# A change to a kernel

A Trainium2 kernel in Tile. Each change is traced through the code before it is run; then its result is given, and at the end why.

## The inputs

From the reference program:

~~~python
D_MODEL = 1024
BATCH = 1
SEQ = 256
DEPTH = 2
CHUNK = 64
Q_BLOCK = 128
ROPE_THETA = 10000.0
RMS_EPS = 1e-6
D_FF = 2816
DA_HEADS = 4
DA_HEAD_DIM = 64
DA_V_DIM = 2 * DA_HEAD_DIM
DA_WIDTH = DA_HEADS * DA_V_DIM
ML_HEADS = 4
ML_QK_DIM = 64
ML_V_DIM = 128
ML_WIDTH = ML_HEADS * ML_V_DIM
ML_CONV = 4
ML_QK_COLS = 2 * ML_HEADS * ML_QK_DIM
MIX_WIDTH = DA_WIDTH + ML_WIDTH
COLS = (DA_HEADS * 2 * DA_HEAD_DIM, DA_HEADS * 2 * DA_HEAD_DIM, DA_WIDTH,
        ML_QK_COLS, ML_WIDTH, ML_WIDTH, 2 * ML_HEADS)
SPLIT_IDX = tuple(int(s) for s in np.cumsum(COLS)[:-1])
IN_COLS = int(sum(COLS))
kernel_name = 'hybrid_diffattn_mlstm_macaron'
_drawn_inputs = setup_inputs
def setup_inputs(seed: int = 0) -> dict:
    key = jax.random.key(seed)
    ks = jax.random.split(key, 13)
    f32 = jnp.float32
    x = jax.random.normal(ks[0], (BATCH, SEQ, D_MODEL), f32)
    ffn_w_in = jax.random.normal(ks[1], (DEPTH, 2, D_MODEL, 2 * D_FF), f32) * D_MODEL ** -0.5
    ffn_w_out = jax.random.normal(ks[2], (DEPTH, 2, D_FF, D_MODEL), f32) * D_FF ** -0.5
    norm_gains = 1.0 + 0.05 * jax.random.normal(ks[3], (DEPTH, 6, D_MODEL), f32)
    mix_w_in = jax.random.normal(ks[4], (DEPTH, D_MODEL, IN_COLS), f32) * D_MODEL ** -0.5
    mix_w_out = jax.random.normal(ks[5], (DEPTH, MIX_WIDTH, D_MODEL), f32) * MIX_WIDTH ** -0.5
    da_lambda = 0.1 * jax.random.normal(ks[6], (DEPTH, 4, DA_HEAD_DIM), f32)
    da_subln_g = 1.0 + 0.05 * jax.random.normal(ks[7], (DEPTH, DA_V_DIM), f32)
    ml_conv_w = jax.random.normal(ks[8], (DEPTH, ML_CONV, ML_QK_COLS), f32) * ML_CONV ** -0.5
    ml_conv_b = 0.01 * jax.random.normal(ks[9], (DEPTH, ML_QK_COLS), f32)
    ml_gate_b = jnp.concatenate([
        0.1 * jax.random.normal(ks[10], (DEPTH, ML_HEADS), f32),
        jax.random.uniform(ks[11], (DEPTH, ML_HEADS), f32, minval=3.0, maxval=6.0)], axis=-1)
    ml_norm_g = 1.0 + 0.05 * jax.random.normal(ks[12], (DEPTH, ML_V_DIM), f32)
    return {'x': x, 'ffn_w_in': ffn_w_in, 'ffn_w_out': ffn_w_out, 'norm_gains': norm_gains,
            'mix_w_in': mix_w_in, 'mix_w_out': mix_w_out, 'da_lambda': da_lambda,
            'da_subln_g': da_subln_g, 'ml_conv_w': ml_conv_w, 'ml_conv_b': ml_conv_b,
            'ml_gate_b': ml_gate_b, 'ml_norm_g': ml_norm_g}
def setup_inputs(seed=0):
    import zlib
    import numpy as np
    out = dict(_drawn_inputs(seed))
    spreads = {}
    factors = {'ml_conv_b': 7.249}
    for name, (base, spread) in spreads.items():
        noise = np.random.default_rng([zlib.crc32(name.encode()), seed]).standard_normal(out[name].shape)
        drawn = base * np.exp(spread * noise) if base else spread * noise
        out[name] = __import__('jax').numpy.asarray(drawn.astype(out[name].dtype))
    for name, factor in factors.items():
        out[name] = (out[name] * factor).astype(out[name].dtype)
    return out
~~~

## The kernel

This version passes the check below. Parts that the changes do not touch are left out, as marked.

~~~python
import contextlib
import math
import numpy as np
import concourse.bass as bass
from concourse import mybir
F32 = mybir.dt.float32
F32R = mybir.dt.float32r
AF = mybir.ActivationFunctionType
ALU = mybir.AluOpType
AX = mybir.AxisListType
PSUM = bass.MemoryType.PSUM
P = 128
D = 1024
S = 256
NT = S // P
L = 2
DFF = 2816
NC_FF = DFF // 256
KT = D // P
CH = P
EPS = 1e-6
BIG = -1.0e30
DEFER = 3
AHEAD = 2
AT = (0, 2, 6, 6, 7, 22, 24, 24, 24, 24, 36, 31, 24, 38, 34, 40, 40, 52, 52, 57, 61, 60, 61, 67, 67, 69, 71, 78, 74, 74, 78, 84)
FIRST = """W5 T000 T001 A000 A001 B000 B001 W1 T002 T003 H00 L00 A002 A003 B002 B003 W1 M000 H01 L01
# ... lines 27 to 29 left out
SCRATCH = 1024
FILL = 896
CFILL = 384
PIECES_FFN = 3 * NC_FF
MIX_GROUPS = (1536, 0, 512, 2048, 1024, 2560)
PIECES_MIX = 2 * len(MIX_GROUPS) + 4
PIECES_LAYER = 2 * PIECES_FFN + PIECES_MIX
C1 = (("wg", (L, KT, 8)), ("rope", (2, NT, 64)), ("convw", (L, 4, 4)), ("convb", (L, 4)),
      ("gda", (L,)), ("gml", (L,)), ("gateb", (L, 8)))
def _lam_init(l):
    return 0.8 - 0.6 * math.exp(-0.3 * l)
def _pack(inp):
# ... lines 42 to 47 left out
    def ffn(at, l, f):
        a = w_in[l, f].reshape(2, 4, P, 2, NC_FF, 256)
        a = a.transpose(4, 0, 2, 1, 3, 5).reshape(NC_FF, 2, P, 2048)
        b = w_out[l, f].reshape(NC_FF, 2, P, D).transpose(0, 2, 1, 3).reshape(NC_FF, P, 2048)
        order = [a[0, 0], a[0, 1]]
        for c in range(1, NC_FF):
            order += [a[c, 0], a[c, 1], b[c - 1]]
        for piece in order + [b[NC_FF - 1]]:
            w[at] = piece
            at += 1
    for l in range(L):
        at = l * PIECES_LAYER
        ffn(at, l, 0)
        at += PIECES_FFN
        for n, lo in enumerate(MIX_GROUPS):
            a = m_in[l][:, lo:lo + 512].reshape(2, 4, P, 512).transpose(0, 2, 1, 3)
            w[at + 2 * n:at + 2 * n + 2] = a.reshape(2, P, 2048)
# ... lines 65 to 78 left out
    inv = (f32(10000.0) ** (-np.arange(0, 64, 2, dtype=f32) / f32(64))).astype(f32)
    ang = np.arange(S, dtype=f32)[:, None] * inv[None, :]
    cos, sin = np.cos(ang).astype(f32), np.sin(ang).astype(f32)
    rope = np.stack([np.concatenate([cos, cos], 1), np.concatenate([-sin, sin], 1)])
    s = np.arange(P)[:, None]
    j = np.arange(P)[None, :]
    mask = np.where((s // CH == j // CH) & (s <= j), 0.0, BIG).astype(f32)
    first = (np.arange(S) % CH == 0)
    scan = np.stack([np.where(first, 0.0, 1.0), np.where(first, BIG, 0.0)]).astype(f32)
    def everywhere(v):
        return np.broadcast_to(np.asarray(v).reshape(1, -1), (P, np.asarray(v).size))
# ... lines 90 to 102 left out
class _Trunk:
    def __init__(self, tc, a, out, pools):
        self.tc, self.nc, self.a, self.out = tc, tc.nc, a, out
        self.const, self.wr, self.wl, self.wh, self.tr, self.k2, self.k4, self.ded, self.hp, self.sm, self.ps = pools
        self.piece_at = 0
        self.n = 0
        self.turns = []
        self.halves = 0
        self.lend = True
    def name(self, s):
        self.n += 1
        return f"{s}_{self.n}"
    TAGS = {"kwn": ("kwn", 2), "aT0": ("aT0", 1), "aT1": ("aT1", 1)}
    for _n in ("nat", "ra", "rb", "rv", "tmp", "y", "so", "xg"):
        TAGS[_n] = ("ev", 5)
    def t2(self, nm, shape=(P, 512), dt=F32):
        tag, bufs = self.TAGS.get(nm, ("k2", 4))
        return self.k2.tile(list(shape), dt, tag=tag, bufs=bufs, name=self.name(nm))
    def t4(self, nm, shape):
        return self.k4.tile(list(shape), F32, tag="k4", name=self.name(nm))
    def small(self, nm, shape, bufs=None):
        return self.sm.tile(list(shape), F32, tag=nm, name=self.name(nm))
    def junk_tile(self, n=512):
        return self.k2.tile([P, n], mybir.dt.bfloat16, tag="junk", bufs=2, name=self.name("junk"))
    def bank(self, tag, shape=(P, 512)):
        return self.ps.tile(list(shape), F32, tag=tag, name=self.name(tag))
    def bank_pin(self, shape=(P, 512)):
        return self.ps.tile(list(shape), F32, tag="pin", bufs=2, name=self.name("pin"))
    def bank_tr(self, shape=(P, 512)):
        return self.ps.tile(list(shape), F32, tag="ptr", bufs=2, name=self.name("ptr"))
    def bank_bk(self, shape=(P, 512)):
        return self.ps.tile(list(shape), F32, tag="bk", bufs=4, name=self.name("bk"))
    def constants(self):
        t = self.const.tile([P, P + L * 3 * KT], F32, name="c_0")
        self.nc.scalar.dma_start(t, self.a["c0"])
        self.ident, self.gpre = t[:, 0:P], t[:, P:]
    def constants_mix(self):
        nc, a = self.nc, self.a
        c1 = self.const.tile([P, sum(math.prod(v) for _, v in C1)], F32, name="c_1")
        self.after(nc.sync.dma_start(c1, a["c1"]), [self.load])
        at = 0
        for name, shape in C1:
            n = math.prod(shape)
            dims = " ".join("abc"[:len(shape)])
            v = c1[:, at:at + n].rearrange(f"p ({dims}) -> p {dims}", **dict(zip("abc", shape)))
            setattr(self, name, v)
            at += n
        self.scan = self.const.tile([100, 2, S], F32, name="c_scan")
        self.after(nc.sync.dma_start(self.scan.rearrange("p a b -> p (a b)"), a["scan"]), [self.load])
        for l in range(L):
            nc.gpsimd.tensor_scalar(self.gda[:, l:l + 1], self.gda[:, l:l + 1], 1.0 - _lam_init(l), None, op0=ALU.mult)
        nc.gpsimd.tensor_scalar(self.gml, self.gml, 0.5, None, op0=ALU.mult)
        self.wgc = self.const.tile([P, L, KT, 16], F32R, name="c_wgc")
        ia = nc.scalar.activation(self.wgc[:, :, :, 0:8], self.wg, AF.Copy)
        iv = nc.vector.tensor_tensor(self.wgc[:, :, :, 8:16], self.wg, self.wgc[:, :, :, 0:8].bitcast(F32), op=ALU.subtract)
        self.fold = self.const.tile([16, 8], F32, name="c_fold")
        self.after(nc.vector.tensor_tensor(self.fold, self.ident[0:16, 0:8], self.ident[0:16, 8:16], op=ALU.add), [iv])
        mraw = self.t2("mraw", (P, P))
        self.after(nc.sync.dma_start(mraw, a["mask"]), [self.load])
        self.mask = self.const.tile([P, P], F32R, name="c_mask")
        self.identr = self.const.tile([P, P], F32R, name="c_identr")
        nc.scalar.activation(self.mask, mraw, AF.Copy)
        self.after(nc.scalar.activation(self.identr, self.ident, AF.Copy), [ia])
        lamv = self.t2("lamv", (P, L, 4, 64))
        self.after(nc.sync.dma_start(lamv.rearrange("p l a b -> p l (a b)"), a["lam"].partition_broadcast(P)), [self.load])
        prod = self.t2("lamp", (P, L, 2, 64))
        nc.vector.tensor_tensor(prod, lamv[:, :, 0::2, :], lamv[:, :, 1::2, :], op=ALU.mult)
        sums = self.const.tile([P, L, 2], F32, name="c_lams")
        nc.vector.tensor_reduce(sums, prod, axis=AX.X, op=ALU.add)
        self.lamsum = sums
        self.neglam = self.const.tile([P, L], F32, name="c_neglam")
        self.g2 = self.ded.tile([P, NT, 2, 4, 32], F32, name="g2")
        nc.gpsimd.memset(self.g2, 0.0)
        self.hot = self.const.tile([100, 4], F32, name="c_hot")
        ih = nc.vector.tensor_reduce(self.hot, self.ident[0:100].rearrange("p (a b) -> p b a", a=4)[:, 0:4, :], axis=AX.X,
                                     op=ALU.add)
        self.after(ih, [iv])
        self.ul = self.ded.tile([100, S], F32R, name="ul")
        nc.gpsimd.memset(self.ul.bitcast(F32), 0.0)
        for p in (64, 96):
            nc.gpsimd.memset(self.ul[p:p + 4].bitcast(F32), 1.0)
        self.md = self.ded.tile([100, NT, 4, P], F32R, name="md")
        nc.gpsimd.memset(self.md.bitcast(F32), 0.0)
        for t in range(NT):
            i = nc.scalar.activation(self.md[0:36, t], self.hot[0:36].unsqueeze(2).broadcast_to([36, 4, P]), AF.Copy)
            self.after(i, [ia])
        self.hotp = self.const.tile([36, 2, P], F32R, name="c_hotp")
        self.after(nc.vector.tensor_copy(self.hotp.rearrange("p a (b d) -> p (a b) d", b=2),
                                         self.hot[0:36].unsqueeze(2).broadcast_to([36, 4, 64])), [iv])
        self.qk = self.ded.tile([P, 4, S], F32, name="qk")
        self.qd = self.ded.tile([P, 2, CH], F32, name="qd")
        self.vx = self.ded.tile([P, NT, 4, P + 1], F32, name="vx")
        self.wt = self.ded.tile([P, NT, 2, 2, P], F32, name="wt")
        nc.gpsimd.memset(self.vx, 1.0)
        self.xpad = self.ded.tile([P, 4, S + 3], F32, name="xpad")
        nc.gpsimd.memset(self.xpad[:, :, 0:3], 0.0)
    def after(self, ins, others):
        for o in others:
            self.tc.add_manual_dep(ins.ins, o.ins.name, mybir.DependencyInfo(
                mybir.DependencyClass.NoSync, mybir.DependencyReason.DATA), reason="turn")
    def table(self, name, last=None):
        self.loaded = self.nc.scalar.preload_act_table_set(name)
        self.after(self.loaded, self.users + ([last] if last else []))
        self.users = []
    def func(self, *args, **kw):
        i = self.nc.scalar.activation(*args, **kw)
        self.after(i, [self.loaded])
        self.users.append(i)
        return i
    def piece(self):
        parts = self.begin_piece()
        return [parts(), parts()]
    def begin_piece(self):
        nc, i = self.nc, self.piece_at
        self.piece_at += 1
        raw = self.raw_tile(i)
        self.load = nc.sync.dma_start(raw.rearrange("p a b -> p (a b)"), self.a["w"][i])
        js = iter(range(2))
        def part():
            j = next(js)
            lo, hi = self.half_tiles(i, j)
            ia = nc.scalar.activation(hi, raw[:, j], AF.Copy)
            iv = nc.vector.tensor_tensor(lo, raw[:, j], hi.bitcast(F32), op=ALU.subtract)
            for oa, ov in self.turns.pop(0) if self.turns else ():
                self.after(ia, [oa] if oa else [])
                self.after(iv, [ov] if ov else [])
            return hi, lo
        return part
    def half_tiles(self, i, j):
        pools = (self.k4, "k4", self.k4, "k4") if self.lend and self.halves % 10 in (2, 5, 8) else (self.wl, "wl", self.wh, "wh")
        self.halves += 1
        return [pools[n].tile([P, 1024], F32R, tag=pools[n + 1], name=f"{nm}_{i}_{j}") for n, nm in ((0, "wl"), (2, "wh"))]
    def raw_tile(self, i):
        return self.wr.tile([P, 2, 1024], F32, tag="wr", name=f"wr_{i}")
    def start(self):
        nc, a = self.nc, self.a
        sp, act = nc.sync, nc.scalar
        def load_x(q, t, hf, c=slice(0, 512)):
            q.dma_start(self.x[t][:, hf * 512 + c.start:hf * 512 + c.stop], a["x"][t, hf][:, c])
        def load_w(q, i, k, n=1):
            if k == 0:
                self.early[i] = self.raw_tile(i)
            q.dma_start(self.early[i].rearrange("p a b -> p (a b)")[:, k * 512:(k + n) * 512].rearrange("p (k c) -> p k c", k=n),
                        a["w"][i].rearrange("a b -> (a b)").rearrange("(k p c) -> p k c", k=4, p=P)[:, k:k + n])
        self.constants()
        load_x(sp, 0, 0, slice(0, 256))
        load_x(sp, 0, 0, slice(256, 512))
        load_w(act, 0, 0)
        load_w(sp, 0, 1)
# ... lines 252 to 260 left out
    def first_chunk(self, pins, xT):
        nc = self.nc
        ptr, th, tl, hi, lo = {}, {}, {}, {}, {}
        def T(t, hf, k):
            if k % 2 == 0:
                bank = (self.bank_pin if hf else self.bank_bk)((P, 4, P)) if k else self.bank_tr((P, 4, P))
                for j in range(k, k + 2):
                    ptr[t, hf, j] = bank[:, j, :]
            if k == 0:
                th[t, hf] = self.tr.tile([P, 4, P], F32R, tag="th", name=self.name("th"))
                tl[t, hf] = self.tr.tile([P, 4, P], F32R, tag="tl", name=self.name("tl"))
                xT[t].append((th[t, hf], tl[t, hf]))
            at = (4 * hf + k) * P
            nc.tensor.transpose(ptr[t, hf, k], self.x[t][:, at:at + P], self.ident)
        def gain(hf, k):
            return self.gpre[:, 4 * hf + k:4 * hf + k + 1]
        def A(t, hf, k):
            nc.scalar.activation(th[t, hf][:, k], ptr[t, hf, k], AF.Copy, scale=gain(hf, k))
        def B(t, hf, k):
            nc.vector.scalar_tensor_tensor(tl[t, hf][:, k], ptr[t, hf, k], gain(hf, k), th[t, hf][:, k].bitcast(F32),
                                           op0=ALU.mult, op1=ALU.subtract)
        def raw(i, k):
            return self.early[i].rearrange("p a b -> p (a b)")[:, k * 512:(k + 1) * 512]
        def H(i, k):
            if k % 2 == 0:
                lo[i, k // 2], hi[i, k // 2] = self.half_tiles(i, k // 2)
            self.cast = nc.scalar.activation(self.cols({k // 2: (hi[i, k // 2], lo[i, k // 2])}, k)[0], raw(i, k), AF.Copy)
        def L(i, k):
            wh, wl = self.cols({k // 2: (hi[i, k // 2], lo[i, k // 2])}, k)
            self.split = nc.vector.tensor_tensor(wl, raw(i, k), wh.bitcast(F32), op=ALU.subtract)
        def M(t, i, k):
            wh, wl = self.cols({k // 2: (hi[i, k // 2], lo[i, k // 2])}, k)
            xh, xl = th[t, i][:, k], tl[t, i][:, k]
            start, stop = (i, k) == (0, 0), (i, k) == (1, 3)
            nc.tensor.matmul(pins[t], xh, wh, start=start, stop=False)
            nc.tensor.matmul(pins[t], xl, wh, start=False, stop=False)
            nc.tensor.matmul(pins[t], xh, wl, start=False, stop=stop)
        ops = dict(T=T, A=A, B=B, H=H, L=L, M=M, W=self.warm)
        for step in FIRST.split():
            ops[step[0]](*(int(c) for c in step[1:]))
    def warm(self, n):
        bank = self.bank_bk()
        for _ in range(n):
            self.nc.tensor.matmul(bank, self.zero[:, 0:P], self.zero, start=True, stop=True)
    @staticmethod
    def cols(piece, k):
        c = slice((k % 2) * 512, (k % 2) * 512 + 512)
        hi, lo = piece[k // 2]
        return hi[:, c], lo[:, c]
    def mm3(self, ps, xh, xl, wh, wl, start, stop):
        mm = self.nc.tensor.matmul
        mm(ps, xh, wh, start=start, stop=False)
        mm(ps, xh, wl, start=False, stop=False)
        mm(ps, xl, wh, start=False, stop=stop)
    def rsqrt(self, ss, width=1):
        r = self.small(f"rs{width}", (P, width))
        self.nc.gpsimd.tensor_tensor(r, ss, self.half[:, :width], op=ALU.pow)
        return r
    def prenorm(self, t, gi):
        return [self.prenorm_half(t, gi, hf) for hf in range(2)]
    def prenorm_half(self, t, gi, hf):
        nc, x = self.nc, self.x[t]
        ptr = self.bank_tr((P, 4, P))
        for k in range(4):
            nc.tensor.transpose(ptr[:, k, :], x[:, (4 * hf + k) * P:(4 * hf + k + 1) * P], self.ident)
        xg = self.t2("xg", (P, 4, P))
        th = self.tr.tile([P, 4, P], F32R, tag="th", name=self.name("th"))
        tl = self.tr.tile([P, 4, P], F32R, tag="tl", name=self.name("tl"))
# ... lines 329 to 331 left out
        iv = nc.vector.tensor_tensor(tl, xg, th.bitcast(F32), op=ALU.subtract)
        self.last = (ia, iv)
        return th, tl
    def square(self, t, hf, ss):
        return self.nc.scalar.activation(self.junk_tile(), self.x[t][:, hf * 512:hf * 512 + 512], AF.Square,
                                         scale=1.0 / 32, accum_out=ss[:, hf:hf + 1])
    def rstd(self, t):
        ss = self.small("ss", (P, 2))
        for hf in range(2):
            self.square(t, hf, ss)
        return self.rsqrt_sum(ss, EPS)
    def rsqrt_sum(self, ss, eps):
        s1 = self.small("s1", (P, 1))
        self.nc.vector.scalar_tensor_tensor(s1, ss[:, 0:1], eps, ss[:, 1:2], op0=ALU.add, op1=ALU.add)
        return self.rsqrt(s1)
    def load_gpost(self, gi):
        g = self.const.tile([P, D], F32, tag="gpost", bufs=1, name=self.name("gpost"))
        self.after(self.nc.sync.dma_start(g, self.a["gpost"][gi].partition_broadcast(P)), [self.load])
        return g
    def postnorm(self, t, po, g, half, store=False):
        nc, x = self.nc, self.x[t]
        ss = self.small("ssp", (P, 2))
        tmp = [self.t2("tmp") for _ in range(2)]
        def square(hf):
            return nc.scalar.activation(self.junk_tile(), po[hf], AF.Square, scale=1.0 / (16 if half else 32),
                                        accum_out=ss[:, hf:hf + 1])
        def scaled(hf):
            nc.vector.tensor_tensor(tmp[hf], po[hf], g[:, hf * 512:hf * 512 + 512], op=ALU.mult)
        square(0)
        scaled(0)
        ia = square(1)
        r = self.rsqrt_sum(ss, EPS * (4 if half else 1))
        scaled(1)
        for lo, n in ((0, 512), (512, 256), (768, 256)) if store else ((0, 512), (512, 512)):
            c, k = slice(lo, lo + n), slice(lo % 512, lo % 512 + n)
            iv = nc.vector.scalar_tensor_tensor(x[:, c], tmp[lo // 512][:, k], r, x[:, c], op0=ALU.mult, op1=ALU.add)
            if store:
                (nc.scalar if lo == 512 else nc.sync).dma_start(self.out[t][:, c], x[:, c])
        return ia, iv
    def run(self, phases):
        xT, r, last = [], [], []
        def enter(t, ph):
            xT.append(self.prenorm(t, ph))
            last.append(self.last)
        region = contextlib.ExitStack()
        post = []
        for ph in range(phases):
            half = ph % 3 != 1
            now = (xT, r)
            seen = 0
            self.turns = [[], [], [], [], last[:1], post] if ph else []
            for step in (self.ffn if half else self.mixer)(now, ph):
                if step == "second":
                    enter(1, ph)
                    r.append(self.rstd(1))
                    self.turns = [last[1:]] * 6
                elif step == "running":
                    region.close()
                elif step == "middle":
                    if ph == 0:
                        self.constants_mix()
                elif step == "ending":
                    region.enter_context(self.tc.manual_schedule(engines={mybir.EngineType.PE}))
                elif step == "next":
                    if ph + 1 < phases:
                        xT, r, last = [], [], []
                        enter(0, ph + 1)
                else:
                    post = [self.postnorm(seen, step[1], step[2], half, ph + 1 == phases)]
                    seen += 1
                    if seen == NT and ph + 1 < phases:
                        r.append(self.rstd(0))
        region.close()
    def ffn_hidden(self, pin, r):
        nc = self.nc
        sil = self.t2("sil", (P, 256))
        self.func(sil, pin[:, 0:256], AF.Silu, scale=r)
        h = self.t2("h", (P, 256))
        nc.vector.scalar_tensor_tensor(h, pin[:, 256:512], r, sil, op0=ALU.mult, op1=ALU.mult)
        return h
    def ffn_split(self, h):
        nc = self.nc
        ptr = self.bank_tr((P, 2, P))
        for k in range(2):
            nc.tensor.transpose(ptr[:, k, :], h[:, k * P:(k + 1) * P], self.ident)
        hh = self.hp.tile([P, 2, P], F32R, tag="hh", name=self.name("hh"))
        hl = self.hp.tile([P, 2, P], F32R, tag="hl", name=self.name("hl"))
        nc.scalar.activation(hh, ptr, AF.Copy)
        nc.vector.tensor_tensor(hl, ptr, hh.bitcast(F32), op=ALU.subtract)
        return hh, hl
    def ffn_evac(self, pin, r):
        return self.ffn_split(self.ffn_hidden(pin, r))
    def ffn(self, pre, gi_post):
        xT, r = pre
        def in_piece(t, kh, pin, w):
            xh, xl = xT[t][kh]
            for k in range(4):
                self.mm3(pin, xh[:, k, :], xl[:, k, :], *self.cols(w, k),
                         start=kh == 0 and k == 0, stop=kh == 1 and k == 3)
        def out_part(c, t, h, wo):
            hh, hl = h[t]
            for hf in range(2):
                for k in range(2):
                    self.mm3(po[t][hf], hh[:, k, :], hl[:, k, :], *self.cols(wo, 2 * k + hf),
                             start=c == 0 and k == 0, stop=c == NC_FF - 1 and k == 1)
        po, pend = None, []
        if not xT:
            xT += [[], []]
            pins = [self.bank_bk() for _ in range(NT)]
            self.piece_at = 2
            with self.tc.manual_schedule(engines={mybir.EngineType.PE, mybir.EngineType.Activation, mybir.EngineType.DVE}):
                self.first_chunk(pins, xT)
            self.turns = [[(self.cast, self.split)]]
            for t in range(NT):
                ss = self.small("ss", (P, 2))
                for hf in range(2):
                    self.after(self.square(t, hf, ss), [self.cast])
                r.append(self.rsqrt_sum(ss, EPS))
            h = [self.ffn_evac(pins[t], r[t]) for t in range(NT)]
            begin = 1
        else:
            w0 = [self.piece(), self.piece()]
            w1 = [self.piece()]
            pa, pa1 = self.bank_pin(), self.bank_pin()
            in_piece(0, 0, pa, w0[0])
            in_piece(0, 1, pa, w0[1])
            ha = self.ffn_hidden(pa, r[0])
            yield "second"
            in_piece(0, 0, pa1, w1[0])
            ha = self.ffn_split(ha)
            pb = self.bank_pin()
            in_piece(1, 0, pb, w0[0])
            in_piece(1, 1, pb, w0[1])
            yield "running"
            w1.append(self.piece())
            in_piece(0, 1, pa1, w1[1])
            hb = self.ffn_evac(pb, r[1])
            pend = [(0, [ha, hb], self.piece())]
            pb1 = self.bank_pin()
            ha1 = self.ffn_evac(pa1, r[0])
            in_piece(1, 0, pb1, w1[0])
            in_piece(1, 1, pb1, w1[1])
            po = [[self.bank_bk() for _ in range(2)] for _ in range(NT)]
            for t in range(NT):
                out_part(0, t, *pend[0][1:])
            pend = []
            h = [ha1, self.ffn_evac(pb1, r[1])]
            begin = 2
        for c in range(begin, NC_FF):
            ws = [self.piece(), self.piece()]
            pend.append((c - 1, h, self.piece()))
            if c == 3:
                g = self.load_gpost(gi_post)
                yield "middle"
            pins = [self.bank_pin() for _ in range(NT)]
            for kh in range(2):
                for t in range(NT):
                    in_piece(t, kh, pins[t], ws[kh])
            if c == NC_FF - 1:
                break
            h = [self.ffn_evac(pins[t], r[t]) for t in range(NT)]
            if len(pend) == DEFER - 1 or po is None:
                if po is None:
                    po = [[self.bank_bk() for _ in range(2)] for _ in range(NT)]
                cc, hc, wo = pend.pop(0)
                for t in range(NT):
                    out_part(cc, t, hc, wo)
        yield "ending"
        h = [self.ffn_evac(pins[0], r[0]), None]
        pend.append((c, h, self.piece()))
        out_part(pend[0][0], 0, *pend[0][1:])
        h[1] = self.ffn_evac(pins[1], r[1])
        for p in pend[1:]:
            out_part(p[0], 0, *p[1:])
        yield "done", po[0], g
        for p in pend[:-1]:
            out_part(p[0], 1, *p[1:])
        yield "next"
        out_part(pend[-1][0], 1, *pend[-1][1:])
        yield "done", po[1], g
    def mixer(self, pre, gi_post):
        m = _Mixer(self, pre, gi_post // 3)
        ws = [self.piece(), self.piece()]
        self.lend = False
        ws1 = [self.piece()]
        pins, pins1 = [self.bank_pin()], [self.bank_pin()]
        m.part(0, 0, pins[0], ws[0])
        m.part(0, 1, pins[0], ws[1])
        m.gate_part(0)
        m.conv_input(0, pins[0])
        yield "second"
        m.part(0, 0, pins1[0], ws1[0])
        m.conv_input_t(0)
        pins.append(self.bank_pin())
        ws1.append(self.piece())
        m.gate_part(1)
        gpost = []
        m.traverse(self, pins[1], ws, pins1, ws1, lambda: gpost.append(self.load_gpost(gi_post)))
        gpost = gpost[0]
        self.lend = True
        ws = [self.piece() for _ in range(4)]
        po = [[self.bank_bk() for _ in range(2)] for _ in range(NT)]
        def outp(t, part, hf):
            for k in range(4):
                yh, yl = m.yT[t][part]
                self.mm3(po[t][hf], yh[:, k, :], yl[:, k, :], *self.cols(ws[2 * part + k // 2], 2 * (k % 2) + hf),
                         start=part == 0 and k == 0, stop=part == 1 and k == 3)
        outp(0, 0, 0)
        m.outputs_ml(0)
        outp(0, 0, 1)
        outp(0, 1, 0)
        m.outputs_ml(1)
        outp(0, 1, 1)
        yield "done", po[0], gpost
        outp(1, 0, 0)
        outp(1, 0, 1)
        yield "next"
        outp(1, 1, 0)
        outp(1, 1, 1)
        yield "done", po[1], gpost
    def lambdas(self):
        nc = self.nc
        self.func(self.lamsum, self.lamsum, AF.Exp)
        for i in range(L):
            n = self.neglam[:, i:i + 1]
            nc.vector.tensor_tensor(n, self.lamsum[:, i, 1:2], self.lamsum[:, i, 0:1], op=ALU.subtract)
            nc.vector.tensor_scalar(n, n, -_lam_init(i), None, op0=ALU.add)
class _Mixer:
    def __init__(self, tr, pre, l):
        self.tr, self.l = tr, l
        self.xT, self.r = pre
        self.yT = [[None, None] for _ in range(NT)]
        self.conved = None
        self.rot, self.qkT, self.so, self.p = [], [], [], {}
        self.aT, self.lsum, self.hn, self.y = [None] * NT, [None] * NT, [None] * NT, [None] * NT
        nc = tr.nc
        self.T, self.mm, self.act = nc.tensor.transpose, nc.tensor.matmul, nc.scalar.activation
        self.stt, self.tt = nc.vector.scalar_tensor_tensor, nc.vector.tensor_tensor
        self.ts = nc.vector.tensor_scalar
    def traverse(self, tr, pin, ws, pins1, ws1, load_gpost):
        steps = [(lambda k=k: self.part_step(1, k // 4, k % 4, pin, ws[k // 4])) for k in range(8)]
        late = {8: [lambda: self.conv_input(1, pin)]}
        def group(evac, pieces, pins, order=((0, 0), (0, 1), (1, 0), (1, 1))):
            for kh, t in order:
                for k in range(4):
                    steps.append(lambda t=t, kh=kh, k=k: self.part_step(t, kh, k, pins(t), pieces[kh]))
                if kh == 1:
                    late.setdefault(len(steps), []).append(lambda t=t: evac(pins(t), t))
        def new_bank():
            banks = {}
            def get(t):
                if t not in banks:
                    banks[t] = tr.bank_pin()
                return banks[t]
            return get
        b1 = {0: pins1[0]}
        def pin1(t):
            if t not in b1:
                b1[t] = tr.bank_pin()
            return b1[t]
        group(self.rope, ws1, pin1, order=((1, 0), (0, 1), (1, 1)))
        casts = []
        for evac in (self.rope, self.values_ml, self.values_da, self.output_gate):
            at = len(steps)
            pieces = [[None, None], [None, None]]
            for kh in range(2):
                begin = []
                for j in range(2):
                    def cast(kh=kh, j=j, pieces=pieces, begin=begin):
                        if not begin:
                            begin.append(tr.begin_piece())
                        pieces[kh][j] = begin[0]()
                    casts.append((at + 8 * kh + 2 * j, cast))
            group(evac, pieces, new_bank())
        stages = {}
        for at, stage in self.stages():
            stages.setdefault(at, []).append(stage)
        stages.setdefault(50, []).append(load_gpost)
        for s in range(len(steps) + 1):
            while casts and casts[0][0] <= s + AHEAD:
                casts.pop(0)[1]()
            for f in late.get(s, []) + stages.get(s, []):
# ... lines 614 to 616 left out
    def stages(self):
        return zip(AT, (
            self.gate_copy,
            self.gate_inputs,
# ... lines 621 to 651 left out
    def part(self, t, kh, pin, w):
        for k in range(4):
            self.part_step(t, kh, k, pin, w)
    def part_step(self, t, kh, k, pin, w):
        xh, xl = self.xT[t][kh]
        self.tr.mm3(pin, xh[:, k, :], xl[:, k, :], *self.tr.cols(w, k), start=kh == 0 and k == 0, stop=kh == 1 and k == 3)
    def transposed(self, a, tag="ptr"):
        ptr = self.tr.bank_tr((P, 4, P)) if tag == "ptr" else self.tr.bank_bk((P, 4, P))
        for b in range(4):
            self.T(ptr[:, b, :], a[:, b * P:(b + 1) * P], self.tr.ident)
        return ptr
    def hilo(self, ptr, gain):
        th = self.tr.tr.tile([P, 4, P], F32R, tag="th", name=self.tr.name("yh"))
        tl = self.tr.tr.tile([P, 4, P], F32R, tag="tl", name=self.tr.name("yl"))
        self.act(th, ptr, AF.Copy, scale=gain)
        self.stt(tl, ptr, gain, th.bitcast(F32), op0=ALU.mult, op1=ALU.subtract)
        return th, tl
    def conv_input(self, t, pin):
        tr = self.tr
        if t == 0:
            self.xpad = tr.xpad
        nat = tr.t2("nat")
        with tr.tc.high_priority():
            self.act(nat, pin, AF.Copy, scale=self.r[t])
        self.nat = nat
    def conv_input_t(self, t):
        self.act(self.xpad[:, :, 3 + t * P:3 + (t + 1) * P], self.transposed(self.nat), AF.Copy)
    def conv(self, blocks):
        tr, l = self.tr, self.l
        if self.conved is None:
            self.conved = tr.t4("conv", (P, 4, S))
        conv = self.conved
        for b in blocks:
            self.act(conv[:, b, :], self.xpad[:, b, 0:S], AF.Identity, scale=tr.convw[:, l, b, 0:1],
                     bias=tr.convb[:, l, b:b + 1])
            for j in range(1, 4):
                self.stt(conv[:, b, :], self.xpad[:, b, j:j + S], tr.convw[:, l, b, j:j + 1], conv[:, b, :],
                         op0=ALU.mult, op1=ALU.add)
    def conv_silu(self):
        tr, conv = self.tr, self.conved
        tr.func(tr.qk, conv, AF.Silu)
        self.q, self.kT = tr.qk[:, 0:2, :], tr.qk[:, 2:4, :]
        tr.table("exp_and_others")
    def gate_part(self, t):
        tr, l, mm = self.tr, self.l, self.mm
        if t == 0:
            self.pgt = tr.bank_bk((16, NT, P))
        for kt in range(KT):
            xh, xl = (v[:, kt % 4, :] for v in self.xT[t][kt // 4])
            mm(self.pgt[:, t, :], tr.wgc[:, l, kt, :], xh, start=kt == 0, stop=False)
            mm(self.pgt[:, t, :], tr.wgc[:, l, kt, :], xl, start=False, stop=kt == KT - 1)
    def gate_copy(self):
        self.gT = self.tr.t2("gT", (16, NT, P))
        self.tr.table("natural_log_exp_and_others", self.act(self.gT, self.pgt, AF.Copy))
    def gate_inputs(self):
        tr, l, gT = self.tr, self.l, self.gT
        pg = tr.bank_bk((P, NT, 8))
        self.gn = tr.small("gn", (P, NT, 8))
        for t in range(NT):
            self.mm(pg[:, t, :], gT[:, t, :], tr.fold, start=True, stop=True)
        for t in range(NT):
            self.stt(self.gn[:, t, :], pg[:, t, :], self.r[t], tr.gateb[:, l, :], op0=ALU.mult, op1=ALU.add)
        for t in range(NT):
            tr.nc.gpsimd.tensor_copy(tr.g2[:, t, 0, :, 0:4], self.gn[:, t, 0:4].unsqueeze(1).broadcast_to([P, 4, 4]))
    def gate_logs(self):
        tr, gn = self.tr, self.gn
        lg = self.lg = tr.small("lg", (P, NT, 4))
        self.stt(lg, gn[:, :, 4:8], -1.0, gn[:, :, 4:8], op0=ALU.mult, op1=ALU.min)
        tr.func(lg, lg, AF.Exp)
        tr.func(lg, lg, AF.Ln, bias=1.0)
        if self.l == 0:
            tr.lambdas()
    def gate_log_f(self):
        for t in range(NT):
            self.stt(self.tr.g2[:, t, 1, :, 0:4], self.gn[:, t, 4:8].unsqueeze(1).broadcast_to([P, 4, 4]), 0.0,
                     self.lg[:, t].unsqueeze(1).broadcast_to([P, 4, 4]), op0=ALU.min, op1=ALU.subtract)
    def gate_rows(self):
        tr, T, g2 = self.tr, self.T, self.tr.g2
        ptg = self.ptg = tr.bank_bk((100, 2, S))
        for i in (1, 0):
            for t in range(NT):
                T(ptg[:, i, t * P:(t + 1) * P], g2[:, t, i].rearrange("p a b -> p (a b)")[:, 0:100], tr.ident)
# ... lines 734 to 755 left out
    def gate_exps(self, t):
        tr = self.tr
        cols = slice(t * P, t * P + P)
        pe = tr.bank_bk()
        self.mm(pe, tr.ul[:, cols], tr.md[:, t].rearrange("p h j -> p (h j)"), start=True, stop=False)
        self.mm(pe, tr.identr, tr.mask.unsqueeze(1).broadcast_to([P, 4, P]), start=False, stop=True)
        eE = tr.t2("eE")
        tr.func(eE, pe, AF.Exp)
        self.eE.append(eE)
    def gate_decays(self):
        tr, tt = self.tr, self.tt
        bc, u, M = (v[0:36] for v in (self.bc, self.u, self.M))
        ex = self.ex = tr.t4("ex", (36, 2, S))
        tt(ex[:, 0, 0:CH], u[:, 0:CH], M[:, CH - 1:CH].broadcast_to([36, CH]), op=ALU.subtract)
        tt(ex[:, 0, CH:S], self.mp[0:36, 1:2].broadcast_to([36, CH]), M[:, CH:S], op=ALU.subtract)
        self.stt(ex[:, 1, :], bc, -1.0, M, op0=ALU.mult, op1=ALU.subtract)
        tr.func(ex, ex, AF.Exp)
        tr.table("silu_and_others")
        eh = self.eh = tr.t2("eh", (36, CH), F32R)
        self.act(eh, ex[:, 0, CH:S], AF.Copy)
        tt(eh[32:36], ex[32:36, 0, CH:S], eh[32:36].bitcast(F32), op=ALU.subtract)
    def weighted_qk(self):
        tr, nc = self.tr, self.tr.nc
        pdb = tr.bank_bk((P, 2, CH))
        for pr in range(2):
            self.mm(pdb[:, pr, :], tr.hotp[:, pr, :], self.eh, start=True, stop=True)
        ptn = tr.bank_bk((P, 1 + NT, 4))
        for n, row in enumerate((self.ex[0:4, 0, 0:P], self.ex[0:4, 1, 0:P], self.ex[0:4, 1, P:S])):
            self.T(ptn[:, n, :], row, tr.ident[0:4, 0:4])
        self.wem = tr.small("wem", (P, 1 + NT, 4))
# ... lines 786 to 793 left out
    def intra_weights(self):
        tr, mm = self.tr, self.mm
        pss = [tr.bank_bk((P, NT, 2, P)) for _ in range(2)]
        for t in range(NT):
            cols = slice(t * P, t * P + P)
            for pr in range(2):
                for hh in range(2):
                    rows = slice(hh * 64, hh * 64 + 64)
                    mm(pss[hh][:, t, pr, :], self.kT[rows, pr, cols], self.q[rows, pr, cols], start=True, stop=True)
        for t in range(NT):
            for hh in range(2):
                eE = self.eE[t].rearrange("p (a b j) -> p a b j", a=2, b=2)
                self.stt(tr.wt[:, t, :, hh, :], pss[hh][:, t], 0.125, eE[:, :, hh, :], op0=ALU.mult, op1=ALU.mult)
    def rope(self, pin, t):
        tr, tt = self.tr, self.tt
        v, a, b = tr.t2("rv"), tr.t2("ra"), tr.t2("rb")
        v8, a8, b8 = (i.rearrange("p (g d) -> p g d", g=8) for i in (v, a, b))
        with tr.tc.high_priority():
            self.act(v, pin, AF.Copy, scale=self.r[t])
            tt(a8, v8, tr.rope[:, 0, t, :].unsqueeze(1).broadcast_to([P, 8, 64]), op=ALU.mult)
            for lo, hi in ((0, 32), (32, 0)):
                sn = tr.rope[:, 1, t, lo:lo + 32].unsqueeze(1).broadcast_to([P, 8, 32])
                tt(b8[:, :, lo:lo + 32], v8[:, :, hi:hi + 32], sn, op=ALU.mult)
            tt(a, a, b, op=ALU.add)
        self.rot.append(a)
    def roped(self, i, t, scale):
        if t == 0:
            self.qkT.append(self.tr.t4("qkT", (P, 4, S)))
        self.act(self.qkT[i][:, :, t * P:(t + 1) * P], self.transposed(self.rot[2 * i + t]), AF.Copy, scale=scale)
    def values_da(self, pin, t):
        if t == 0:
            self.vd = self.tr.t4("vd", (P, NT, 512))
        with self.tr.tc.high_priority():
            self.act(self.vd[:, t, :], pin, AF.Copy, scale=self.r[t])
    def scores(self, t, h0):
        tr, nc = self.tr, self.tr.nc
        nk, nh = P * (t + 1), 4 // (t + 1)
        if h0 == 0:
            self.aT[t] = tr.t2(f"aT{t}", (P, t + 1, 4, P))
            self.mx = tr.small("mx", (P, 2, 4))
            self.lsum[t] = tr.small("lsum", (P, 2, 4))
        hs = slice(h0, h0 + nh)
        pcs = [tr.bank_bk((P, nh, nk)) for _ in range(2)]
        for h in range(nh):
            for c in range(2):
                rows = slice(c * 64, c * 64 + 64)
                self.mm(pcs[c][:, h, :], self.qkT[0][rows, h0 + h, t * P:(t + 1) * P],
                        self.qkT[1][rows, h0 + h, 0:nk], start=True, stop=True)
        for c in range(2):
            nc.vector.memset(pcs[c][0:64, :, nk - 64:nk], BIG)
            nc.vector.tensor_reduce(self.mx[:, c, hs], pcs[c], axis=AX.X, op=ALU.max, negate=True)
        if t:
            p = [tr.t2("p", (P, 2, nk)) for _ in range(nh)]
# ... lines 847 to 856 left out
    def combine(self, t, h0):
        tr, nc, l = self.tr, self.tr.nc, self.l
        nk, nh = P * (t + 1), 4 // (t + 1)
        hs = slice(h0, h0 + nh)
        lsum, aT = self.lsum[t], self.aT[t]
        c1 = tr.small("c1", (P, nh))
# ... lines 863 to 871 left out
    def attend(self, t):
        tr, l = self.tr, self.l
        po = tr.bank_bk((P, 4, P))
        for h in range(4):
            for kt in range(t + 1):
                self.mm(po[:, h, :], self.aT[t][:, kt, h, :], self.vd[:, kt, h * P:(h + 1) * P],
                        start=kt == 0, stop=kt == t)
        ss = tr.small("ssa", (P, 4))
        for h in range(4):
            self.act(tr.junk_tile(P), po[:, h, :], AF.Square, scale=2.0 ** -3.5, accum_out=ss[:, h:h + 1])
        l2 = tr.small("l2", (P, 4))
        self.tt(l2, self.lsum[t][:, 0, :], self.lsum[t][:, 0, :], op=ALU.mult)
        self.stt(ss, l2, EPS, ss, op0=ALU.mult, op1=ALU.add)
        sc = tr.rsqrt(ss, 4)
        y = tr.t2("y", (P, 4, P))
        self.tt(y, po, sc.unsqueeze(2).broadcast_to([P, 4, P]), op=ALU.mult)
        self.y[t] = y
    def attended(self, t):
        y = self.transposed(self.y[t].rearrange("p h e -> p (h e)"))
        self.yT[t][0] = self.hilo(y, self.tr.gda[:, self.l:self.l + 1])
    def values_ml(self, pin, t):
        with self.tr.tc.high_priority():
            self.act(self.tr.vx[:, t, :, 0:P], pin.rearrange("p (h e) -> p h e", h=4),
                                            AF.Copy, scale=self.r[t])
    def state(self):
        tr = self.tr
        pd = tr.bank_bk((P, 2, P + 1))
        for pr in range(2):
            for hh in range(2):
                self.mm(pd[hh * 64:hh * 64 + 64, pr, :], self.kwn[:, 2 * pr + hh, :], tr.vx[:, 0, 2 * pr + hh, :],
                        start=True, stop=True)
        self.C = tr.small("C", (P, 2, P + 1))
        tr.nc.vector.tensor_copy(self.C, pd)
    def numerators(self, t):
        tr, mm = self.tr, self.mm
        num = [tr.bank_bk((P, 2, P + 1)) for _ in range(2)]
        for pr in range(2):
            for hh in range(2):
                mm(num[hh][:, pr, :], tr.wt[:, t, pr, hh, :], tr.vx[:, t, 2 * pr + hh, :],
                   start=pr == 0, stop=t == 0, skip_group_check=True)
        if t:
            for pr in range(2):
                for hh in range(2):
                    rows = slice(hh * 64, hh * 64 + 64)
                    mm(num[hh][:, pr, :], tr.qd[rows, pr, :], self.C[rows, pr, :], start=False, stop=True,
                       skip_group_check=True)
        return num
    def output_gate(self, pin, t):
        tr = self.tr
        rh = tr.small("rhalf", (P, 1))
        self.ts(rh, self.r[t], 0.5, None, op0=ALU.mult)
        so = tr.t2("so", (P, 4, P))
        with tr.tc.high_priority():
            tr.func(so.rearrange("p h e -> p (h e)"), pin, AF.Tanh, scale=rh)
        self.stt(so, so, 1.0, self.hn[t], op0=ALU.add, op1=ALU.mult)
        self.so.append(so)
    def normed_ml(self, t):
        tr, act, tt = self.tr, self.act, self.tt
        num = self.numerators(t)
        ss = tr.small("ssm", (P, 4))
        dm = tr.small("dm", (P, 4))
        for h in range(4):
            act(tr.junk_tile(P), num[h % 2][:, h // 2, 0:P], AF.Square, scale=2.0 ** -3.5, accum_out=ss[:, h:h + 1])
        for hh in range(2):
            act(dm[:, hh::2], num[hh][:, :, P], AF.Abs)
        tt(dm, dm, self.wem[:, 1 + t, :], op=ALU.max)
        tt(dm, dm, dm, op=ALU.mult)
        self.stt(ss, dm, EPS, ss, op0=ALU.mult, op1=ALU.add)
        self.ts(ss, ss, 1e-37, 1e37, op0=ALU.max, op1=ALU.min)
        sc = tr.rsqrt(ss, 4)
        y = tr.t2("hn", (P, 4, P))
        for hh in range(2):
            tt(y[:, hh::2, :], num[hh][:, :, 0:P], sc[:, hh::2].unsqueeze(2).broadcast_to([P, 2, P]), op=ALU.mult)
        self.hn[t] = y
    def outputs_ml(self, t):
        y = self.transposed(self.so[t].rearrange("p h e -> p (h e)"))
        self.yT[t][1] = self.hilo(y, self.tr.gml[:, self.l:self.l + 1])
def _trunk(tc, a, out, phases=3 * L):
    nc = tc.nc
    with contextlib.ExitStack() as st:
        def pool(name, bufs, **kw):
            return st.enter_context(tc.tile_pool(name=name, bufs=bufs, **kw))
        fill = pool("fill", 1)
        fill.tile([P, FILL // 4], F32, name="fill")
        wr, wl, wh, trp, k4 = pool("wr", 3), pool("wl", 7), pool("wh", 7), pool("tr", 6), pool("k4", 6)
        hp, k2, const, ded = pool("hp", 4), pool("k2", 10), pool("const", 1), pool("ded", 1)
        const.tile([P, CFILL // 4], F32, name="cfill")
        pools = (const, wr, wl, wh, trp, k2, k4, ded, hp, pool("sm", 2), pool("ps", 1, space=PSUM))
        tr = _Trunk(tc, a, out, pools)
        tr.x = [tr.const.tile([P, D], F32, name=f"x{t}") for t in range(NT)]
        tr.early = {}
        tr.start()
        tr.users = []
        tr.table("silu_and_others")
        tr.half = tr.const.tile([P, 16], F32, name="c_half")
        nc.gpsimd.memset(tr.half, -0.5)
        tr.run(phases)
def kernel(**inputs):
    import concourse.bacc as bacc
    import concourse.tile as tile
    from concourse.bass_utils import run_bass_kernel_spmd
    nc = bacc.Bacc("TRN2", target_bir_lowering=False, num_devices=1, dynamic_dma_scratch_size=SCRATCH)
    arrays, aps = {}, {}
    for name, v in _pack(inputs).items():
        arrays[f"in_{name}_dram"] = v
        aps[name] = nc.dram_tensor(f"in_{name}_dram", v.shape, mybir.dt.from_np(v.dtype), kind="ExternalInput").ap()
    out = nc.dram_tensor("out_0_dram", (NT, P, D), F32, kind="ExternalOutput").ap()
    with tile.TileContext(nc, schedule_with_timeline_sim=True) as tc:
        _trunk(tc, aps, out)
    res = run_bass_kernel_spmd(nc, [arrays], core_ids=[0])
    return res.results[0]["out_0_dram"].reshape(1, S, D)
~~~

## The check

Each version is built for the chip and then run in the instruction-level simulator with its race detector on. The run must end, and the outputs must be finite and agree with the reference within bounds. A version can fail by a data race, a semaphore race, a deadlock, NaN or inf, wrong values, a read of memory that it has not written, or a refusal by the build. The simulator fills memory that was never written with NaN and refuses most reads of bytes that still belong to an earlier tile. Tile gives a tile its slot at its first write; tiles of one tag take their slots in the order in which the code first writes them, while other ready work may be reordered; a deadlock over slots is found when the kernel is built.

## Change 1, to the kernel above

~~~diff
--- before.py
+++ after.py
@@ -200,6 +200,11 @@
         for o in others:
             self.tc.add_manual_dep(ins.ins, o.ins.name, mybir.DependencyInfo(
                 mybir.DependencyClass.NoSync, mybir.DependencyReason.DATA), reason="turn")
+    def behind(self, ins, other):
+        step = self.nc.gpsimd.memset(self.sm.tile([1, 1], F32, tag="turn", name=self.name("turn")), 0.0)
+        for a, b in ((step, other), (ins, step)):
+            self.tc.add_manual_dep(a.ins, b.ins.name, mybir.DependencyInfo(
+                mybir.DependencyClass.Sync, mybir.DependencyReason.DATA), reason="turn")
     def table(self, name, last=None):
         self.loaded = self.nc.scalar.preload_act_table_set(name)
         self.after(self.loaded, self.users + ([last] if last else []))
@@ -434,6 +439,29 @@
                 for k in range(2):
                     self.mm3(po[t][hf], hh[:, k, :], hl[:, k, :], *self.cols(wo, 2 * k + hf),
                              start=c == 0 and k == 0, stop=c == NC_FF - 1 and k == 1)
+        last = [None] * 4
+        def rows_of(orders):
+            for pair in zip(*orders):
+                for half, (t, hf, c, h, wo) in enumerate(pair):
+                    b, rows = 2 * t + hf, slice(half * 64, half * 64 + 64)
+                    for k in range(2):
+                        for lhs, rhs in ((0, 0), (0, 1), (1, 0)):
+                            todo[half].append((b, half, po[t][hf], h[t][lhs][rows, k, :], self.cols(wo, 2 * k + hf)[rhs][rows]))
+                for both in zip(*todo):
+                    for b, half, bank, x, w in both:
+                        i = self.nc.tensor.matmul(bank, x, w, start=last[b] is None, stop=False, skip_group_check=True)
+                        if last[b] and last[b][0] != half:
+                            self.behind(i, last[b][1])
+                        last[b] = half, i
+                for v in todo:
+                    v.clear()
+        def out_rows(c, h, wo):
+            p = (c, h, wo)
+            rows_of([[(t, hf, *p) for t, hf in order] for order in
+                     (((0, 0), (0, 1), (1, 0), (1, 1)), ((1, 0), (1, 1), (0, 0), (0, 1)))])
+        def out_tile(t, ps):
+            rows_of([[(t, hf, *p) for hf in order for p in ps] for order in ((0, 1), (1, 0))])
+        todo, last = [[], []], [None] * 4
         po, pend = None, []
         if not xT:
             xT += [[], []]
@@ -472,8 +500,7 @@
             in_piece(1, 0, pb1, w1[0])
             in_piece(1, 1, pb1, w1[1])
             po = [[self.bank_bk() for _ in range(2)] for _ in range(NT)]
-            for t in range(NT):
-                out_part(0, t, *pend[0][1:])
+            out_rows(0, *pend[0][1:])
             pend = []
             h = [ha1, self.ffn_evac(pb1, r[1])]
             begin = 2
@@ -494,20 +521,15 @@
                 if po is None:
                     po = [[self.bank_bk() for _ in range(2)] for _ in range(NT)]
                 cc, hc, wo = pend.pop(0)
-                for t in range(NT):
-                    out_part(cc, t, hc, wo)
+                out_rows(cc, hc, wo)
         yield "ending"
         h = [self.ffn_evac(pins[0], r[0]), None]
         pend.append((c, h, self.piece()))
-        out_part(pend[0][0], 0, *pend[0][1:])
         h[1] = self.ffn_evac(pins[1], r[1])
-        for p in pend[1:]:
-            out_part(p[0], 0, *p[1:])
+        out_tile(0, pend)
         yield "done", po[0], g
-        for p in pend[:-1]:
-            out_part(p[0], 1, *p[1:])
         yield "next"
-        out_part(pend[-1][0], 1, *pend[-1][1:])
+        out_tile(1, pend)
         yield "done", po[1], g
     def mixer(self, pre, gi_post):
         m = _Mixer(self, pre, gi_post // 3)
~~~

### Trace

1. The diff, hunk by hunk.
 - `behind`: a new method. It makes a GpSimd memset on a new `[1, 1]` tile (pool `sm`, tag `turn`, 2 slots) and two Sync edges, other → memset → ins.
 - In `ffn`: new `rows_of`, `out_rows`, `out_tile`, `todo` and `last`. They cut the output product's 128-row contraction into rows 0-63 and 64-127, over the four `po` banks (tag `bk`).
 - Begin block of later phases: two `out_part` calls become `out_rows(0, ...)`.
 - Loop: two `out_part` calls become `out_rows(cc, hc, wo)`.
 - Ending: five places that called `out_part` become `out_tile(0, pend)` before the first `"done"` and `out_tile(1, pend)` after `"next"`. This alters how long the `hh`/`hl` tiles (pool `hp`, 4 slots per tag) and the weight halves stay in use.

2. `behind`. The memset writes a one-partition SBUF tile, legal for GpSimd. Its edges are Sync, so the matmul waits for the memset and the memset waits for the earlier matmul. Every edge points forward in code order. The tile has no reader, so a slot frees after its memset. Growth is two tiny slots, so no space sum is needed.

3. `rows_of` within one pair. Can two row tiles meet in one bank? `out_rows`, pair 1: half 0 takes (0,0), bank 0, and half 1 takes (1,0), bank 2. Each queue holds 2 × 3 = 6 matmuls, interleaved. Pair 2 is banks 1 and 3, pair 3 banks 2 and 0, pair 4 banks 3 and 1. The PSUM page of the Trainium skill says different row tiles must not access one bank at once, and that software must see to it. At pair 3, half 0 enters bank 2 where `last[2][0]` is 1, so `if last[b] and last[b][0] != half` calls `behind`. The later five matmuls of that half follow the first as writes to the same bank. `last` persists between calls, so the next chunk's half 0 in bank 0 is also put behind half 1. That closes the collision question.

4. Flags. `start=last[b] is None` is true once per bank, over 128 output partitions and 512 columns, so it covers the whole bank. Everything later accumulates. No matmul has `stop=True`. The PSUM page of the Trainium skill states that the last-matmul flag has no observable effect on hardware, and `skip_group_check=True` is passed. The stale name `last` is set again with `todo` before any call, and `po` is read at call time.

5. Operands. `h[t][lhs][rows, k, :]` is 64 partitions × 128 columns, and `self.cols(...)[rhs][rows]` is 64 × 512 at the same partitions, starting at 0 or 64. Both agree. The three products are hh·wh, hh·wl and hl·wh, because `cols` returns (hi, lo) and `h[t]` is (hh, hl). They match `mm3`.

6. Loop, phase 0, which tiles are pending. `begin = 1`. At c = 1 `pend` is [0], `po is None`, and 0 is popped. At c = 2 `pend` is [1], length 1, with no pop (`DEFER - 1` is 2). At c = 3 it is [1, 2] and 1 is popped. At c = 9 it is [7, 8], h9 is made, and 7 is popped, leaving [8]. At c = 10 = `NC_FF - 1` it is [8, 9], and the loop breaks before a pop. In the ending, `pend.append((c, h, self.piece()))` gives [8, 9, 10].

7. Slots of `hh` in the loop. At c = 9, tiles 7_0, 7_1, 8_0, 8_1 fill the 4 slots of `pool("hp", 4)`, and 9_0 needs one. `out_rows(7)` reads only chunk 7's tiles and needs nothing of chunk 9. It can therefore run before the write of 9_0, since PE is not held to code order there. No cycle arises.

8. Slots of `hh` in the ending. After chunk 7 is done, the four slots hold 8_0, 8_1, 9_0, 9_1. `h = [self.ffn_evac(pins[0], r[0]), None]` needs a fifth, 10_0. Which tile can be released first? Before the change, `out_part(pend[0][0], 0, ...)` was the whole use of 8_0. It ran both `hf` for chunk 8 before anything needed chunk 10, so 10_0 got that slot. Chunk 8's tile 1 was likewise finished in `pend[:-1]` before 10_1 was read.

9. Now `out_tile(0, pend)`. The list is `[(t, hf, *p) for hf in order for p in ps]`, with `hf` outermost. Half 0 visits bank 0 for 8, 9, 10, then bank 1 for 8, 9, 10. Half 1 visits bank 1 for 8, 9, 10, then bank 0 for 8, 9, 10. The pairs by chunk are 8, 9, 10, 8, 9, 10. Pair 3 reads 10_0. Pair 4 reads 8_0 again, rows 0-63 for bank 1 and rows 64-127 for bank 0.

10. Does a release of 8_0 depend on 10_0? The release follows all of its readers, pair 4 included. At pair 4 half 1 enters bank 0, whose `last` is half 0's final matmul of chunk 10, so `behind` makes pair 4 wait on pair 3. Pair 3 reads 10_0, and 10_0's first write, `nc.scalar.activation(hh, ptr, AF.Copy)`, needs a slot. The chain closes on itself: 10_0 → pair 3 → memset → pair 4 → release of 8_0 → slot for 10_0.

11. Could another slot serve? 9_0 is read in pair 5, after pair 4 in the same bank by accumulation order. 8_1 and 9_1 are read in `out_tile(1, pend)`, whose bank 2 order is half 0 for 8, 9, 10 and then half 1 for 8, 9, 10. Their second use stands behind half 0's matmul of chunk 10 there, which needs 10_1. Since 10_1 is first written after 10_0 in the same tag, it cannot come earlier. None of the four is freed without 10_0.

12. Could scheduling escape it? `"ending"` also enters `manual_schedule(engines={mybir.EngineType.PE})`, which holds PE to code order, with both `out_tile` calls as written. Even without that, the Sync edges of step 10 keep the cycle. The tag `hl`, also 4 slots, has the same cycle.

13. Weight halves in the ending: three pieces, 6 halves, against 7 `wl` and 7 `wh` slots plus lent `k4` ones. They can be held together, so this place does not decide. `postnorm` is partly left out and does not bear on the cycle.

14. Weighing. The row-tile collision, flags and operands hold. The slot cycle arises in phase 0's ending on every schedule: five live `hh` tiles are required where four slots exist, and the traversal keeps all chunks alive until chunk 10 has been used. Such a deadlock over slots should be found when the kernel is built, before any value is computed. The forecast is a deadlock.

Verdict before the run: it deadlocks (chance of passing: 4 in 100).

### Result

The version deadlocked.

~~~text
DeadlockException: Deadlock detected!
Tile hh_224_1869 (needed by I-1871, InstActivation from kernel.py::424) is waiting for a slot of tag 'hh' of pool 'hp' (bufs=4); all of that tag's slots are held by hh_184_1535, hh_189_1546, hh_204_1701, hh_209_1712.
Tile wr_38_2445 (needed by I-2446, InstDMACopy from kernel.py::224) is waiting for a slot of tag 'wr' of pool 'wr' (bufs=3); all of that tag's slots are held by wr_35_2131, wr_36_2236, wr_37_2354.
If the tiles on a line above must be live at the same time, raise bufs= for their tag or give some of them another tag.
  line 1001, in kernel: with tile.TileContext(nc, schedule_with_timeline_sim=True) as tc:
~~~

## Trying a fix

Steps 8 to 11 found it: `hh_224_1869` is chunk 10's tile 0, and the four holders are tiles 0 and 1 of chunks 8 and 9. A repair must finish chunk 8 in both banks before chunk 10, by putting `p` outermost in `out_tile`.

~~~diff
--- before.py
+++ after.py
@@ -461,5 +461,5 @@
                      (((0, 0), (0, 1), (1, 0), (1, 1)), ((1, 0), (1, 1), (0, 0), (0, 1)))])
         def out_tile(t, ps):
-            rows_of([[(t, hf, *p) for hf in order for p in ps] for order in ((0, 1), (1, 0))])
+            rows_of([[(t, hf, *p) for p in ps for hf in order] for order in ((0, 1), (1, 0))])
         todo, last = [[], []], [None] * 4
         po, pend = None, []
~~~

Pairs 1 and 2 now end all use of 8_0, so 10_0 gets its slot; pairs 3 and 4 free 9_0 for 10_1. The two early transposes fit the two `ptr` banks. Each half still enters a bank behind the other, now with more `turn` memsets. The space total is unchanged. What remains is a fault hidden until now: groups that never set `stop=True`, or the row-tile ordering itself, which no run has yet tested. Chance of passing: 77 in 100.

The patched version passed the check.

The run confirms that visiting both banks chunk by chunk cures the deadlock; no hidden fault appeared, though the patched version was not run on a chip. The row split stays. The price is order: each `out_tile` call now goes through `behind` 11 times against 3. "Each half still enters a bank behind the other" is false for pair 1, where one half returns to a bank it used last. "A repair must finish chunk 8 in both banks before chunk 10" is too strict: the message also offers a larger `bufs` for the tag.

## Why change 1 failed

The rule is the one that the message shows: a tile gets a slot at its first write, and with all four slots of `pool("hp", 4)` held, at least one holder must be releasable without the new tile. The earlier `out_part(pend[0][0], 0, ...)` protected these lines: it finished chunk 8's first tile before chunk 10 was read. The `wr` line is likely a consequence, pieces stalled behind the stuck work.

On a chip. The build stops while the instructions are being ordered, so no program exists and nothing reaches a chip.

The trace in hindsight. Steps 8 to 11 decided it, and they hold.

Step 1 is false: "five places that called `out_part`". The ending removes four.

Step 2 is false where it says that every edge points forward in code order. `self.behind(i, last[b][1])` is called after the matmul `i` has been written, so the memset comes later in the code than the matmul that waits for it. The patched version keeps these edges and passed, so this was not the fault.

Step 13 is false where it says that `postnorm` is partly left out: it is printed in full, and the lines left out in that part of the code are in `prenorm_half`. This did not matter. The message does not name tag `hl`, so step 12's claim for `hl` was not shown by a run, though the code writes and reads `hl` in the same order. The pass of the patched version shows no collision found by the simulator's check; it leaves step 3's chip question open. It also shows that the check accepts step 4's groups without `stop=True`. No second fault was named.

To carry over. When a change reorders a loop so that every pending chunk is visited before any is finished, count the tiles of each tag that still have a read which must come after the first read of the newest chunk, add that chunk's tile, and compare with that tag's `bufs`.
